# A change to a kernel

A Trainium2 kernel in Tile. Each change is traced through the code before it is run; then its result is given, and at the end why.

## The inputs

From the reference program:

~~~python
D_MODEL = 1024
BATCH = 1
SEQ = 512
DEPTH = 1
CONV_WIDTH = 512
CONV_K = 31
HGRN_HEADS = 4
HGRN_DK = 128
HGRN_DV = 128
HGRN_KW = HGRN_HEADS * HGRN_DK
HGRN_VW = HGRN_HEADS * HGRN_DV
CHUNK = 64
MEM_LEN = 256
XA_HEADS = 4
XA_HEAD_DIM = D_MODEL // XA_HEADS
N_GROUPS = 4
EXPERTS_PER_GROUP = 8
N_EXPERTS = N_GROUPS * EXPERTS_PER_GROUP
TOP_K = 2
D_FF = 512
EPS = 1e-6
ROUTER_BIAS_SCALE = 0.01
_COLS = (CONV_WIDTH, CONV_WIDTH, HGRN_KW, HGRN_KW, HGRN_VW, HGRN_VW, D_MODEL, D_MODEL)
IN_COLS = sum(_COLS)
SPLITS = [sum(_COLS[:i]) for i in range(1, len(_COLS))]
kernel_name = 'hybrid_conv_hgrn2_xattn_hmoe_layer'
_drawn_inputs = setup_inputs
def setup_inputs(seed: int = 0) -> dict:
    key = jax.random.key(seed)
    ks = iter(jax.random.split(key, 32))
    def nrm(shape, fan_in):
        return jax.random.normal(next(ks), shape, jnp.float32) * (fan_in ** -0.5)
    def gain(shape):
        return 1.0 + 0.02 * jax.random.normal(next(ks), shape, jnp.float32)
    def small(shape, scale):
        return scale * jax.random.normal(next(ks), shape, jnp.float32)
    L = DEPTH
    return {
        'x': jax.random.normal(next(ks), (BATCH, SEQ, D_MODEL), jnp.float32),
        'mem': jax.random.normal(next(ks), (BATCH, MEM_LEN, D_MODEL), jnp.float32),
        'norm_mix_g': gain((L, D_MODEL)),
        'w_in': nrm((L, D_MODEL, IN_COLS), D_MODEL),
        'conv_w': nrm((L, CONV_K, CONV_WIDTH), CONV_K),
        'conv_b': small((L, CONV_WIDTH), 0.02),
        'conv_ln_g': gain((L, CONV_WIDTH)),
        'conv_ln_b': small((L, CONV_WIDTH), 0.02),
        'conv_w_out': nrm((L, CONV_WIDTH, D_MODEL), CONV_WIDTH),
        'hgrn_lb_logits': small((L + 1, HGRN_KW), 0.5),
        'hgrn_onorm_g': gain((L, HGRN_DV)),
        'hgrn_w_out': nrm((L, HGRN_VW, D_MODEL), HGRN_VW),
        'w_mix_out': nrm((L, D_MODEL, D_MODEL), D_MODEL),
        'norm_xa_g': gain((L, D_MODEL)),
        'norm_mem_g': gain((L, D_MODEL)),
        'xa_w_q': nrm((L, D_MODEL, D_MODEL), D_MODEL),
        'xa_w_k': nrm((L, D_MODEL, D_MODEL), D_MODEL),
        'xa_w_v': nrm((L, D_MODEL, D_MODEL), D_MODEL),
        'xa_w_o': nrm((L, D_MODEL, D_MODEL), D_MODEL),
        'norm_ffn_g': gain((L, D_MODEL)),
        'router_group_w': nrm((L, D_MODEL, N_GROUPS), D_MODEL),
        'router_group_b': small((L, N_GROUPS), ROUTER_BIAS_SCALE),
        'router_expert_w': nrm((L, D_MODEL, N_EXPERTS), D_MODEL),
        'router_expert_b': small((L, N_EXPERTS), ROUTER_BIAS_SCALE),
        'moe_w_gate': nrm((L, N_EXPERTS, D_MODEL, D_FF), D_MODEL),
        'moe_w_up': nrm((L, N_EXPERTS, D_MODEL, D_FF), D_MODEL),
        'moe_w_down': nrm((L, N_EXPERTS, D_FF, D_MODEL), D_FF),
        'final_norm_g': gain((D_MODEL,)),
    }
def setup_inputs(seed=0):
    import zlib
    import numpy as np
    out = dict(_drawn_inputs(seed))
    spreads = {}
    factors = {'norm_mix_g': 3.029,
     'conv_b': 2.827,
     'conv_ln_g': 12.345,
     'conv_ln_b': 14.28,
     'hgrn_onorm_g': 5.244,
     'norm_xa_g': 8.0,
     'norm_mem_g': 4.897,
     'router_group_b': 44.264,
     'router_expert_b': 38.504,
     'final_norm_g': 9.73,
     'norm_ffn_g': 8.0}
    for name, (base, spread) in spreads.items():
        noise = np.random.default_rng([zlib.crc32(name.encode()), seed]).standard_normal(out[name].shape)
        drawn = base * np.exp(spread * noise) if base else spread * noise
        out[name] = jnp.asarray(drawn.astype(out[name].dtype))
    for name, factor in factors.items():
        out[name] = (out[name] * factor).astype(out[name].dtype)
    return out
~~~

## The kernel

This version passes the check below. Parts that the changes do not touch are left out, as marked.

~~~python
from contextlib import ExitStack
import numpy as np
import concourse.bacc as bacc
import concourse.bass as bass
import concourse.tile as tile
from concourse import bass_utils, mybir
from concourse._compat import with_exitstack
from concourse.bass import ds
F32 = mybir.dt.float32
F32R = mybir.dt.float32r
BF16 = mybir.dt.bfloat16
I32 = mybir.dt.int32
U8 = mybir.dt.uint8
AF = mybir.ActivationFunctionType
OP = mybir.AluOpType
# ... lines 16 to 21 left out
D = 1024
NB = 4
CW = 512
NH = 4
TAPS = 31
MEM = 256
# ... lines 28 to 45 left out
def free_size(ap):
    return int(np.prod(ap.shape[1:]))
def dve_cost(out, kw):
    return 60 + 1.05 * free_size(out)
def act_cost(out, kw):
    return 200 + 0.72 * free_size(out)
def no_cost(out, kw):
    return 0
# ... lines 54 to 60 stand in the diff
               hgrn_lb_logits, hgrn_onorm_g, hgrn_w_out, w_mix_out, norm_xa_g, norm_mem_g,
               xa_w_q, xa_w_k, xa_w_v, xa_w_o, norm_ffn_g, router_group_w, router_group_b,
               router_expert_w, router_expert_b, moe_w_gate, moe_w_up, moe_w_down, final_norm_g,
               out, dbg=None, upto=99):
    nc = tc.nc
    meters = [Meter(e, c) for e, c in ((nc.vector, dve_cost), (nc.scalar, act_cost), (nc.gpsimd, no_cost),
                                       (nc.tensor, pe_cost))]
    V, S, G, PE = meters
# ... lines 69 to 72 left out
    w_in, conv_w, conv_w_out = w_in[0], conv_w[0], conv_w_out[0]
# ... lines 74 to 76 left out
    const = ctx.enter_context(tc.tile_pool(name="const", bufs=1))
# ... lines 78 to 87 left out
    def bank(name):
        return psum.tile([128, 512], F32, name=name, tag="b")
    plan = []
    def plan_t(w, c0, ncols, nk):
        for c in range(c0, c0 + ncols, 256):
            for k in range(0, nk, 4):
                plan.append((w, k, 4, c, 256))
    def plan_n(w, c0, ncols):
        for c in range(c0, c0 + ncols, 512):
            for k in range(0, 8, 2):
                plan.append((w, k, 2, c, 512))
    raws, splits, used = [], [], [0]
    RAW, SPL, WIDE = 4, 3, 16
    extra = []
    def push_raw():
        i = len(raws)
        w, k, nk, c, n = plan[i]
        if i < WIDE:
            if i % 2 == 0:
                raws.append(unit("raw2"))
            else:
                raws.append(raws[i - 1])
# ... lines 110 to 115 left out
        raw = pool.tile([128, 1024], F32, name="raw", tag="raw", bufs=2)
        nc.sync.dma_start(out=raw.rearrange("p (k c) -> p k c", k=nk),
                          in_=w[k * 128:(k + nk) * 128, c:c + n].rearrange("(k p) c -> p k c", p=128))
        raws.append(raw)
    def push_split(lo_eng=None):
        i = len(splits)
        while len(raws) <= i:
            push_raw()
        nk = plan[i][2]
# ... lines 125 to 131 stand in the diff
            push_split()
        while len(raws) < min(i + (RAW if i >= WIDE else RAW + 2), len(plan)):
            push_raw()
        if extra:
            extra.pop(0)()
    def chunk(spl=SPL):
        i = used[0]
        used[0] += 1
# ... lines 140 to 142 left out
    done = set()
    def now():
        return max(m.clock for m in meters[:2])
# ... lines 146 to 163 left out
    def start_thread(gen):
        t = [gen, 0]
        threads.append(t)
        return t
    def until(name):
        while name not in done:
            yield -1
    def mm3(ps, a, b, start, stop):
        PE.matmul(ps, lhsT=a[0], rhs=b[0], start=start, stop=False)
        PE.matmul(ps, lhsT=a[0], rhs=b[1], start=False, stop=False)
        PE.matmul(ps, lhsT=a[1], rhs=b[0], start=False, stop=stop)
    def gemm_t(ncols, nk, act, n, evac, parts=1, mid=None):
        for c in range(0, ncols, 256):
            pss = [bank("pt") for _ in range(2)]
            ws = []
            for kh in range(nk // 4):
                ws.append(chunk(SPL if parts == 1 else 2))
                for f in range(2):
                    if parts == 1:
                        for kk in range(4):
                            k = kh * 4 + kk
                            mm3(pss[f][:, :n], [t[:, kk, f * 128:(f + 1) * 128] for t in ws[kh]], act(k),
                                k == 0, k == nk - 1)
                        if kh == nk // 4 - 1:
                            evac(c // 128 + f, pss[f][:, :n])
                    if f == 0:
                        pump()
                pump()
            if parts > 1:
                m = n // parts
                for q in range(parts):
                    for f in range(2):
                        for k in range(nk):
                            mm3(pss[f][:, q * m:(q + 1) * m],
                                [t[:, k % 4, f * 128:(f + 1) * 128] for t in ws[k // 4]],
                                [t[:, q * m:(q + 1) * m] for t in act(k)], k == 0, k == nk - 1)
                        if q == parts - 1:
                            evac(c // 128 + f, pss[f][:, :n])
                    if mid and q < parts - 1:
                        mid()
    def gemm_n(act, blocks, evac, stagger=False, mid=None):
        pss = [bank("pn") for _ in range(blocks)]
        def part(j, w, b):
            for kk in range(2):
                k = 2 * j + kk
                mm3(pss[b], [t[:, b * 128:(b + 1) * 128] for t in act(k)], [t[:, kk, :] for t in w],
                    k == 0, k == 7)
        for j in range(2 if stagger else 4):
            w = chunk()
            for b in range(blocks):
                part(j, w, b)
                if j == 3:
                    evac(b, pss[b])
            pump()
        if stagger:
            ws = [chunk(2), chunk(2)]
            for b in range(blocks):
                for j in range(2):
                    part(2 + j, ws[j], b)
                    if mid and j == 0:
                        mid(b)
                evac(b, pss[b])
                if b == blocks - 1:
                    ahead(used[0])
    plan_t(xa_w_k, 0, D, 8)
    plan_n(xa_w_v, 0, D)
# ... lines 230 to 235 left out
    plan_t(w_in, 5 * 512, 512, 8)
    plan_t(w_in, 6 * 512, 2 * D, 8)
    plan_t(hgrn_w_out, 0, D, 4)
    plan_t(conv_w_out, 0, D, 4)
    plan_n(w_mix_out, 0, D)
    plan_t(xa_w_q, 0, D, 8)
    plan_n(xa_w_o, 0, D)
# ... lines 243 to 249 stand in the diff
    gmix = q4("gmix")
# ... lines 251 to 256 stand in the diff
        a = ca[:, cat[0]:cat[0] + n]
        cat[0] += n
        assert cat[0] <= 1024
        return a
# ... lines 261 to 266 stand in the diff
    identr = const.tile([128, 128], F32R, name="identr")
    V.tensor_copy(out=identr, in_=ident)
    onesr = const.tile([128, 128], F32R, name="onesr")
    V.tensor_copy(out=onesr, in_=ones)
    st = const.tile([128, 96], F32, name="st")
    def rsqrt(ssq, y, t, n, iters=3):
        V.tensor_scalar(ssq, ssq, 1.0 / n, EPS, op0=OP.mult, op1=OP.add)
        V.tensor_scalar(y.bitcast(I32), ssq.bitcast(I32), 1, None, op0=OP.arith_shift_right)
        V.tensor_scalar(y.bitcast(I32), y.bitcast(I32), -1.0, float(0x5F3759DF), op0=OP.mult, op1=OP.add)
        for _ in range(iters):
            V.scalar_tensor_tensor(t, y, -0.5, ssq, op0=OP.mult, op1=OP.mult)
            V.tensor_tensor(out=t, in0=t, in1=y, op=OP.mult)
            V.scalar_tensor_tensor(y, t, 1.5, y, op0=OP.add, op1=OP.mult)
    def act_pair(name, dt=F32R):
        hi = [unit(name + "h", dt) for _ in range(2)]
        lo = [unit(name + "l", dt) for _ in range(2)]
        hv, lv = ([t.rearrange("p (k t) -> p k t", k=4) for t in s] for s in (hi, lo))
        return hv, lv
    def taker(pair):
        return lambda k: (pair[0][k // 4][:, k % 4, :], pair[1][k // 4][:, k % 4, :])
    def transposed(src, k0, dst_h, dst_l):
        ps = bank("px")
        for k in range(4):
            PE.transpose(ps[:, k * 128:(k + 1) * 128], src[:, (k0 + k) * 128:(k0 + k + 1) * 128], ident)
        pv = ps.rearrange("p (k t) -> p k t", k=4)
# ... lines 292 to 326 stand in the diff
        return vecs[:, vec_at[name] + i:vec_at[name] + i + n]
    hT = act_pair("h")
    act_h = taker(hT)
    fa = carve(12)
    hv = carve(8)
    masks = carve(256).bitcast(U8).rearrange("p (l t) -> p l t", l=8)
    reset = carve(256).bitcast(BF16)
    trib = const.tile([128, 128], BF16, name="trib")
    onesb = const.tile([128, 128], BF16, name="onesb")
    it1 = const.tile([128, 128], F32, name="it1")
    dn = const.tile([128, 32], F32, name="dn")
    e_row = const.tile([128, 32], F32, name="e_row")
    e_col = const.tile([128, 1], I32, name="e_col")
    wr = const.tile([128, 8, 36], F32, name="wr")
    br = const.tile([128, 36], F32, name="br")
    gfn = const.tile([128, 8], F32, name="gfn")
    Mb = const.tile([128, 4, 32], BF16, name="Mb")
    ids = const.tile([1, 32], I32, name="ids")
# ... lines 345 to 356 stand in the diff
            for k2 in range(2):
                sl = slice(b * 128, (b + 1) * 128)
                transposed(t, k2 * 4, hT[0][k2][:, :, sl], hT[1][k2][:, :, sl])
        yield
        pv = bank("pv")
        PE.transpose(pv[:, :128], rows, ident)
        PE.transpose(pv[:, 128:256], trows, ident)
        V.tensor_copy(out=vecs, in_=pv[:, :32])
        V.tensor_copy(out=taps, in_=pv[:, 128:128 + TAPS * 4])
        lbe = tmp[:, 384:400]
        V.tensor_tensor(out=lbe[:, 8:12], in0=vec("lb0", 0, 4), in1=vec("lb1", 0, 4), op=OP.max)
        V.tensor_tensor(out=lbe[:, 0:4], in0=vec("lb0", 0, 4), in1=lbe[:, 8:12], op=OP.subtract)
        V.tensor_tensor(out=lbe[:, 4:8], in0=vec("lb1", 0, 4), in1=lbe[:, 8:12], op=OP.subtract)
        S.activation(lbe[:, 0:8], lbe[:, 0:8], AF.Exp)
        V.tensor_tensor(out=lbe[:, 12:16], in0=lbe[:, 0:4], in1=lbe[:, 4:8], op=OP.add)
# ... lines 372 to 378 left out
        prow, pcol = tmp[:, 512:640].bitcast(I32), tmp[:, 640:768].bitcast(I32)
        G.iota(prow, pattern=[[1, 128]], base=0, channel_multiplier=0)
        G.iota(pcol, pattern=[[0, 128]], base=0, channel_multiplier=1)
        xr = tmp[:, 768:896].bitcast(I32)
        V.tensor_tensor(out=xr, in0=pcol, in1=prow, op=OP.bitwise_xor)
        V.tensor_tensor(out=trib, in0=prow, in1=pcol, op=OP.is_ge)
        caus, half = tmp[:, 896:1024], tmp[:, 1024:1152]
        V.tensor_tensor(out=caus, in0=prow, in1=pcol, op=OP.is_gt)
# ... lines 387 to 390 left out
        V.tensor_copy(out=masks[:, 7, :], in_=ident)
        V.memset(reset, 1.0)
        for b in range(NB):
# ... lines 394 to 398 left out
        nc.scalar.dma_start(out=br[:, 4:36], in_=router_expert_b.to_broadcast([128, 32]))
        nc.scalar.dma_start(out=gfn, in_=norm_ffn_g[0].rearrange("(p k) -> p k", k=8))
        V.memset(onesb, 1.0)
        G.iota(it1, pattern=[[1, 128]], base=1, channel_multiplier=0, allow_small_or_imprecise_dtypes=True)
        G.iota(dn, pattern=[[-1, 32]], base=32, channel_multiplier=0, allow_small_or_imprecise_dtypes=True)
        G.iota(e_row, pattern=[[1, 32]], base=0, channel_multiplier=0, allow_small_or_imprecise_dtypes=True)
        G.iota(e_col, pattern=[[0, 1]], base=0, channel_multiplier=1)
        V.tensor_tensor(out=wr, in0=wr, in1=vec("ffn", 0, 8)[:, :, None].to_broadcast([128, 8, 36]), op=OP.mult)
# ... lines 407 to 415 stand in the diff
    Vn2 = [side("Vn").rearrange("p (b v) -> p b v", b=2) for _ in range(2)]
    Vn = [Vn2[b // 2][:, b % 2, :] for b in range(NB)]
    gemm_n(act_h, NB, lambda b, ps: S.copy(out=Vn[b], in_=ps))
    cum, kT, qT = u4("cum"), u4("kT"), u4("qT")
    def ev_f(i, ps):
        S.activation(cum[:, i, :], ps, AF.Tanh, scale=0.5)
        V.tensor_scalar(kT[:, i, :], cum[:, i, :], fa[:, 4 + i:5 + i], fa[:, i:i + 1], op0=OP.mult, op1=OP.add)
        V.tensor_scalar(cum[:, i, :], cum[:, i, :], fa[:, i:i + 1], fa[:, 8 + i:9 + i], op0=OP.mult, op1=OP.add)
    gemm_t(512, 8, act_h, T, ev_f)
    def ev_silu2(dst, name):
        def ev(i, ps):
            S.activation(dst[:, i, :], ps, AF.Tanh, scale=0.5)
            V.scalar_tensor_tensor(dst[:, i, :], dst[:, i, :], 1.0, ps, op0=OP.add, op1=OP.mult)
            if i == 3:
                done.add(name)
# ... lines 431 to 433 left out
    def hgrn_state():
# ... lines 435 to 437 left out
        for b in range(NB):
            po = bank("po")
            for h in range(NH):
                sl = slice(h * 128, (h + 1) * 128)
                PE.matmul(po[:, sl], lhsT=ST[:, b, sl], rhs=Vn[b][:, sl], start=True, stop=b == 0)
                if b:
                    PE.matmul(po[:, sl], lhsT=qe[:, h, b * 128:(b + 1) * 128], rhs=hs[:, h, :],
                              start=False, stop=True)
            if b < NB - 1:
                pk = bank("pk")
                for h in range(NH):
                    PE.transpose(pk[:, h * 128:(h + 1) * 128], ke[:, h, b * 128:(b + 1) * 128], ident)
                kn = q4("kn")[:, :512]
                S.copy(out=kn, in_=pk)
                yield now()
                pst = bank("pst")
                for h in range(NH):
                    sl = slice(h * 128, (h + 1) * 128)
                    PE.matmul(pst[:, sl], lhsT=kn[:, sl], rhs=Vn[b][:, sl], start=True, stop=True)
# ... lines 457 to 462 left out
            S.copy(out=oN[:, b, :], in_=po)
            yield now()
        ssq, y, t = st[:, 16:32], st[:, 32:48], st[:, 48:64]
        sq = q4("sq")
        for b in range(NB):
            for h in range(NH):
                S.activation(sq[:, :128], oN[:, b, h * 128:(h + 1) * 128], AF.Square,
                             accum_out=ssq[:, b * 4 + h:b * 4 + h + 1])
        yield
        rsqrt(ssq, y, t, 4 * 128)
        V.tensor_scalar(y, y, 0.5, None, op0=OP.mult)
        yield
        for b in range(NB):
            ov = oN[:, b, :].rearrange("p (h v) -> p h v", h=4)
            V.tensor_tensor(out=ov, in0=ov, in1=y[:, b * 4:b * 4 + 4, None].to_broadcast([128, 4, 128]), op=OP.mult)
            yield now()
        yield from until("g")
        ohl.extend((u4("oh", F32R), u4("ol", F32R)))
        for h in range(NH):
            ps = bank("pot")
            for b in range(NB):
                PE.transpose(ps[:, b * 128:(b + 1) * 128], oN[:, b, h * 128:(h + 1) * 128], ident)
            V.scalar_tensor_tensor(gT[:, h, :], ps, vec("on", 0), gT[:, h, :], op0=OP.mult, op1=OP.mult)
            S.activation(ohl[0][:, h, :], gT[:, h, :], AF.Copy, scale=0.5)
            V.scalar_tensor_tensor(ohl[1][:, h, :], gT[:, h, :], 0.5, ohl[0][:, h, :].bitcast(F32),
                                   op0=OP.mult, op1=OP.subtract)
            yield
    def hgrn_scores():
# ... lines 491 to 497 left out
        G.memset(ST, 0.0)
        def scores(li, left, right, at):
            for b in range(NB):
                yield at
                ps = bank("psc")
                for h in range(NH):
                    PE.matmul(ps[:, h * 128:(h + 1) * 128], lhsT=left[:, h, b * 128:(b + 1) * 128],
# ... lines 505 to 509 left out
        for li, m in enumerate(LEVELS):
# ... lines 511 to 513 left out
            V.tensor_tensor(out=zv[:, :, 0, :], in0=mid, in1=cv[:, :, 0, :], op=OP.subtract)
            V.tensor_tensor(out=zv[:, :, 1, :], in0=cv[:, :, 1, :], in1=mid, op=OP.subtract)
            S.activation(z, z, AF.Exp)
            yield
            if prev is None:
                yield from until("q")
            else:
                yield from scores(li - 1, prev, prev, at)
            V.tensor_tensor(out=zv[:, :, 0, :], in0=zv[:, :, 0, :], in1=kv[:, :, 0, :], op=OP.mult)
            V.tensor_tensor(out=zv[:, :, 1, :], in0=zv[:, :, 1, :], in1=qv[:, :, 1, :], op=OP.mult)
            at = now()
            yield
            prev = z
        yield from scores(7, kT, qT, 0)
# ... lines 528 to 534 left out
        V.tensor_tensor(out=kevb, in0=cvb[:, :, 127:128].to_broadcast([128, 16, 128]), in1=cvb, op=OP.subtract)
        S.activation(ke, ke, AF.Exp)
        yield from scores(6, prev, prev, at)
        V.tensor_copy(out=elast, in_=qe.rearrange("p c (n t) -> p (c n) t", t=128)[:, :, 127])
        V.tensor_tensor(out=qe, in0=qe, in1=qT, op=OP.mult)
        yield
        V.tensor_tensor(out=ke, in0=ke, in1=kT, op=OP.mult)
        yield now()
        yield from hgrn_state()
    t_sc = start_thread(hgrn_scores())
    gemm_t(512, 8, act_h, T, ev_silu2(qT, "q"))
    uT = u4("uT")
    chl = []
    def col_sum(pair, name):
        ps = bank(name)
        for c in range(4):
            for j in range(2):
                PE.matmul(ps, lhsT=onesr, rhs=pair[j][:, c, :], start=c + j == 0, stop=c == 3 and j == 1)
        return ps
    def conv():
        cv = u4("cv")
        for c in range(4):
            def tap(t):
                return taps[:, t * 4 + c:t * 4 + c + 1]
            yield from until(("u", c))
            V.tensor_scalar(uT[:, c, :], uT[:, c, :], 0.5, None, op0=OP.mult)
            V.tensor_scalar(cv[:, c, :], uT[:, c, :], tap(TAPS - 1), vec("cb", c), op0=OP.mult, op1=OP.add)
            for t in range(TAPS - 1):
                s = TAPS - 1 - t
# ... lines 564 to 568 left out
        def split_col(src, c):
            S.copy(out=chl[0][:, c, :], in_=src[:, c, :])
            G.tensor_tensor(out=chl[1][:, c, :], in0=src[:, c, :], in1=chl[0][:, c, :].bitcast(F32), op=OP.subtract)
        for c in range(4):
            split_col(cv, c)
            yield now() + 2000
        pmu = col_sum(chl, "pmu")
        mu = q4("mu")[:, :512]
        S.activation(mu, pmu, AF.Copy, scale=1.0 / CW)
        yield
        sq = u4("sq")
        for c in range(4):
            V.tensor_tensor(out=cv[:, c, :], in0=cv[:, c, :], in1=mu, op=OP.subtract)
            S.activation(sq[:, c, :], cv[:, c, :], AF.Square)
            split_col(sq, c)
            yield now() + 2000
# ... lines 585 to 588 left out
        V.tensor_copy(out=v, in_=pvar)
        yield
        V.tensor_scalar(v, v, 1.0 / CW, EPS, op0=OP.mult, op1=OP.add)
        V.tensor_scalar(y.bitcast(I32), v.bitcast(I32), 1, None, op0=OP.arith_shift_right)
        V.tensor_scalar(y.bitcast(I32), y.bitcast(I32), -1.0, float(0x5F3759DF), op0=OP.mult, op1=OP.add)
        yield
        for _ in range(3):
# ... lines 596 to 599 left out
        for c in range(4):
            V.tensor_tensor(out=cv[:, c, :], in0=cv[:, c, :], in1=y, op=OP.mult)
            S.activation(sq[:, c, :], cv[:, c, :], AF.Tanh, scale=hv[:, c:c + 1], bias=hv[:, 4 + c:5 + c])
            V.tensor_scalar(cv[:, c, :], cv[:, c, :], hv[:, c:c + 1], hv[:, 4 + c:5 + c], op0=OP.mult, op1=OP.add)
            V.scalar_tensor_tensor(cv[:, c, :], sq[:, c, :], 1.0, cv[:, c, :], op0=OP.add, op1=OP.mult)
# ... lines 605 to 608 left out
    for c in range(2):
        def ev_cg(i, ps):
            S.activation(uT[:, 2 * c + i, :], ps, AF.Tanh, scale=0.5)
        def ev_ca(i, ps):
            V.scalar_tensor_tensor(uT[:, 2 * c + i, :], uT[:, 2 * c + i, :], 1.0, ps, op0=OP.add, op1=OP.mult)
            done.add(("u", 2 * c + i))
        gemm_t(256, 8, act_h, T, ev_cg)
        gemm_t(256, 8, act_h, T, ev_ca)
    gT = u4("gT")
    gemm_t(512, 8, act_h, T, ev_silu2(gT, "g"))
# ... lines 619 to 622 left out
    def ev_gate(i, ps):
# ... lines 624 to 626 left out
        S.activation(gates[w][i // 4][:, i % 4, :], ps, AF.Tanh, scale=0.5)
    gemm_t(2 * D, 8, act_h, T, ev_gate)
# ... lines 629 to 631 left out
        V.scalar_tensor_tensor(t, t, 1.0, ps, op0=OP.add, op1=OP.mult)
    gemm_t(D, 4, lambda k: (ohl[0][:, k, :], ohl[1][:, k, :]), T, ev_rec)
    drain()
    mT = act_pair("m")
    def ev_conv(i, ps):
        t0, t1 = (gates[w][i // 4][:, i % 4, :] for w in range(2))
        V.scalar_tensor_tensor(t0, t0, 1.0, ps, op0=OP.add, op1=OP.mult)
        V.tensor_tensor(out=t0, in0=t0, in1=t1, op=OP.add)
        h, l = (mT[j][i // 4][:, i % 4, :] for j in range(2))
        S.copy(out=h, in_=t0)
        G.tensor_tensor(out=l, in0=t0, in1=h.bitcast(F32), op=OP.subtract)
    gemm_t(D, 4, lambda k: (chl[0][:, k, :], chl[1][:, k, :]), T, ev_conv)
    gxa = q4("gxa")
    nc.sync.dma_start(out=gxa, in_=norm_xa_g.to_broadcast([128, D]))
    h2T = act_pair("h2")
    def resid(b, c, ps, half, col):
        t = xs[:, b, c * 512:(c + 1) * 512]
        V.scalar_tensor_tensor(t, ps, half, t, op0=OP.mult, op1=OP.add)
        sq = q4("sq")
        S.activation(sq[:, :512], t, AF.Square, accum_out=st[:, col + 4 * c + b:col + 4 * c + b + 1])
    xg = [unit("xg").rearrange("p (b d) -> p b d", b=NB) for _ in range(2)]
# ... lines 653 to 655 left out
    def h2_piece(b, c):
        sl = slice(b * 128, (b + 1) * 128)
        transposed(xg[c][:, b, :], 0, h2T[0][c][:, :, sl], h2T[1][c][:, :, sl])
    def h2_first():
        for b in range(NB):
            gained(b, 0, G)
        yield now() + 1500
        for b in range(NB):
            h2_piece(b, 0)
            yield now()
    gemm_n(taker(mT), NB, lambda b, ps: resid(b, 0, ps, 0.5, 64))
# ... lines 667 to 673 left out
    gemm_n(taker(mT), NB, ev_mix, stagger=True, mid=mid_mix)
    drain()
    dump("x1", xs)
    rq, nrq = st[:, 80:84], st[:, 84:88]
    def rest_of_h2():
        h2_piece(3, 1)
        V.tensor_tensor(out=st[:, 64:68], in0=st[:, 64:68], in1=st[:, 68:72], op=OP.add)
        rsqrt(st[:, 64:68], rq, st[:, 72:76], D)
        V.tensor_scalar(nrq, rq, -1.0 / 16.0, None, op0=OP.mult)
        V.tensor_scalar(rq, rq, 1.0 / 16.0, None, op0=OP.mult)
    mx, sm = st[:, 0:16], st[:, 16:32]
# ... lines 685 to 687 left out
    def scores(h, q2):
        Ps = unit("P").rearrange("p (b m) -> p b m", b=4)
        for b2 in range(2):
            ps = bank("psc")
            for j in range(2):
                b = b2 * 2 + j
                for k in range(2):
                    PE.matmul(ps[:, j * 256:(j + 1) * 256], lhsT=q2[:, k, b * 128:(b + 1) * 128],
                              rhs=keyT[:, h * 2 + k, :], start=k == 0, stop=k == 1)
# ... lines 697 to 700 left out
            for j in range(2):
                b = b2 * 2 + j
                S.activation(Ps[:, b, :256], pv3[:, j, :], AF.Exp, scale=rq[:, b:b + 1],
                             bias=mx[:, a + j:a + j + 1], accum_out=sm[:, a + j:a + j + 1])
        V.reciprocal(sm[:, h * 4:h * 4 + 4], sm[:, h * 4:h * 4 + 4])
        V.tensor_tensor(out=Ps[:, :, :256], in0=Ps[:, :, :256],
                        in1=sm[:, h * 4:h * 4 + 4, None].to_broadcast([128, 4, 256]), op=OP.mult)
        return Ps
    def probs_t(h, Ps):
        PT[h] = q4("PT").rearrange("p (c t) -> p c t", c=2)
        for mc in range(2):
            ps = bank("ppt")
            for b in range(NB):
                PE.transpose(ps[:, b * 128:(b + 1) * 128], Ps[:, b, mc * 128:(mc + 1) * 128], ident)
            if mc:
                V.tensor_copy(out=PT[h][:, mc, :], in_=ps)
            else:
                S.copy(out=PT[h][:, mc, :], in_=ps)
    def pv_out(h):
        for k in range(2):
            i = h * 2 + k
            ps = bank("pot")
            for mc in range(2):
                PE.matmul(ps, lhsT=valN[:, mc, i * 128:(i + 1) * 128], rhs=PT[h][:, mc, :], start=mc == 0, stop=mc == 1)
            hi, lo = (oT[j][i // 4][:, i % 4, :] for j in range(2))
            S.copy(out=hi, in_=ps)
            V.tensor_tensor(out=lo, in0=ps, in1=hi.bitcast(F32), op=OP.subtract)
    Ps = {}
    for h in range(NH):
        q2 = q4("q2").rearrange("p (k t) -> p k t", k=2)
        def ev_q(i, ps):
            if i:
                V.tensor_copy(out=q2[:, i, :], in_=ps)
            else:
                S.copy(out=q2[:, i, :], in_=ps)
        if h:
            gemm_t(256, 8, act_q, T, ev_q)
        else:
            gemm_t(256, 8, act_q, T, ev_q, parts=2, mid=rest_of_h2)
# ... lines 740 to 757 left out
    def segments(p):
        res, s0 = [], 0
        for j, (o, cap) in enumerate(blocks[p]):
            off = 0
            while off < cap:
                n = 32 if s0 % 64 or cap - off < 64 else 64
                res.append((s0, n, j, off))
# ... lines 765 to 778 left out
    def loader():
        for p, blk in enumerate(blocks):
            for w in range(3):
                loaded[p, w] = [[] for _ in blk]
                for i in range(2):
                    for j, (o, cap) in enumerate(blk):
                        if o >= NST and eidx[o] is None:
                            eidx[o] = nc.values_load(ids[0:1, o:o + 1], engines=[SP], min_val=0, max_val=NE - 1)
                        loaded[p, w][j].append(load_unit(expert_src(w, o), i, "w" + "gud"[w]))
# ... lines 788 to 793 left out
    hn = [unit("hn").rearrange("p (b d) -> p b d", b=2) for _ in range(2)]
    hb0 = unit("hb").rearrange("p (k t) -> p k t", k=4)
    for t in (*hn, hb0):
        G.memset(t[:, 0, 0:1], 0.0)
    def hblk(b):
        return hn[b // 2][:, b % 2, :]
    for i in range(2, 10, 2):
        extra.append(lambda i=i: load_ahead(i))
    gemm_n(taker(oT), NB, lambda b, ps: resid(b, 0, ps, 1.0, 32))
    plT, pl = bank("plT"), bank("pl")
# ... lines 804 to 815 left out
    def x2_t(b, half):
        ps = bank("px")
        for k in range(4):
            PE.transpose(ps[:, k * 128:(k + 1) * 128], xs[:, b, (half * 4 + k) * 128:(half * 4 + k + 1) * 128], ident)
        return ps
    def half0():
        for b in range(NB):
            ps = x2_t(b, 0)
            V.tensor_copy(out=hb0[:, :, b * 128:(b + 1) * 128], in_=ps.rearrange("p (k t) -> p k t", k=4))
            yield now()
        for k in range(4):
            PE.matmul(plT[:36, :], lhsT=wr[:, k, :], rhs=hb0[:, k, :], start=k == 0, stop=False, skip_group_check=True)
    def turned(b):
        ps = x2_t(b, 1)
        hb1[b] = q4("hb1")
        S.copy(out=hb1[b][:, 0:512], in_=ps)
    def logits(b):
        sl = slice(b * 128, (b + 1) * 128)
        for k in range(4):
            PE.matmul(plT[:36, sl], lhsT=wr[:, 4 + k, :], rhs=hb1[b][:, k * 128:(k + 1) * 128], start=False,
                      stop=k == 3, skip_group_check=True)
        S.copy(out=hb1[b][:36, 512:640], in_=plT[:36, sl])
    def logits_back(b):
        PE.transpose(pl[:, b * 36:(b + 1) * 36], hb1[b][:36, 512:640], ident[:36, :36])
    def factor(b0, n):
        s0, s1, s2 = (st[:, c + b0:c + b0 + n] for c in (32, 36, 40))
        V.tensor_tensor(out=s0, in0=s0, in1=s1, op=OP.add)
        rsqrt(s0, s1, s2, D)
    def normed(b, eng):
        perm = xs[:, b, :].rearrange("p (q k) -> p k q", k=8)
        h = hblk(b).rearrange("p (k q) -> p k q", k=8)
        if eng is S:
            S.activation(h, perm, AF.Copy, scale=st[:, 36 + b:37 + b])
        else:
            eng.tensor_scalar(h, perm, st[:, 36 + b:37 + b], None, op0=OP.mult)
# ... lines 851 to 858 left out
        V.tensor_reduce(out=v, in_=vals, axis=AX.X, op=OP.max)
        yield
        V.tensor_tensor(out=t, in0=vals, in1=v[:, :, None].to_broadcast([128, nb, n]), op=OP.is_equal)
        yield
        V.tensor_tensor(out=t, in0=t, in1=dn[:, None, :n].to_broadcast([128, nb, n]), op=OP.mult)
        yield
        V.tensor_reduce(out=k, in_=t, axis=AX.X, op=OP.max)
        yield
        V.tensor_tensor(out=sel[:, s], in0=t, in1=k[:, :, None].to_broadcast([128, nb, n]), op=OP.is_equal)
        yield
    def route(b0, nb):
        s = slice(b0, b0 + nb)
        for b in range(b0, b0 + nb):
            V.scalar_tensor_tensor(lg[:, b, :], pl[:, b * 36:(b + 1) * 36], st[:, 36 + b:37 + b], br,
# ... lines 873 to 875 left out
        yield from first_max(gl[:, s], 4, gm, gsel, s)
        V.tensor_scalar(gsel[:, s], gsel[:, s], 1.0, BIG, op0=OP.subtract, op1=OP.mult)
        yield
        V.tensor_tensor(out=em.rearrange("p b (g e) -> p b g e", g=4), in0=em.rearrange("p b (g e) -> p b g e", g=4),
                        in1=gsel[:, s, :, None].to_broadcast([128, nb, 4, 8]), op=OP.add)
        yield
        yield from first_max(em, 32, v0, m0, s)
        V.scalar_tensor_tensor(em, m0[:, s], -4.0 * BIG, em, op0=OP.mult, op1=OP.add)
        yield
        yield from first_max(em, 32, v1, m1, s)
        V.tensor_tensor(out=Mb[:, s], in0=m0[:, s], in1=m1[:, s], op=OP.add)
    ro = route(0, 2)
    def go_on(n):
        for _ in range(n):
# ... lines 890 to 907 left out
    gemm_n(taker(oT), NB, ev_o, stagger=True, mid=mid_o)
    turned(3)
    normed(0, S)
    normed(1, G)
# ... lines 912 to 917 left out
    normed(3, G)
    load_ahead(14)
    dump("x2", xs)
    if upto < 2:
        for b in range(NB):
            nc.sync.dma_start(out=out[b * 128:(b + 1) * 128, :], in_=xs[:, b, :])
        return
    ppos = bank("ppos")
    def positions(b):
        for b2 in range(b + 1):
            PE.matmul(ppos[:, b * 32:(b + 1) * 32], lhsT=trib if b2 == b else onesb, rhs=Mb[:, b2, :],
# ... lines 929 to 931 left out
    for _ in route(2, 2):
# ... lines 933 to 935 left out
    V.tensor_tensor(out=PC[:, :, 0:32], in0=ppos[:, :128].rearrange("p (b e) -> p b e", b=4), in1=Mb, op=OP.mult)
    OHt, XTt = {}, {}
    def one_hot(p, pc):
        OH = pool.tile([128, 1024], F32, name="OH", tag="raw", bufs=2)[:, :512].rearrange("p (b s) -> p b s", b=4)
# ... lines 940 to 947 left out
    def gather(OH):
        XT = side("XT").rearrange("p (k s) -> p k s", k=8)
        for k in range(8):
            if k % 4 == 0:
                ps = bank("pd")
            sl = slice(k % 4 * 128, k % 4 * 128 + 128)
            for b in range(NB):
                PE.matmul(ps[:, sl], lhsT=hblk(b)[:, k * 128:(k + 1) * 128], rhs=OH[:, b, :],
                          start=b == 0, stop=b == NB - 1)
# ... lines 957 to 962 left out
    for b in range(NB):
        PE.matmul(ppos[:, 128:160], lhsT=onesb, rhs=Mb[:, b, :], start=b == 0, stop=b == NB - 1)
    pcnt = bank("pcnt")
    for b in range(NB):
        for j in range(2):
            PE.matmul(pcnt[j * 32:(j + 1) * 32, :1], lhsT=Mb[:, b, :], rhs=onesb[:, :1], start=b == 0, stop=b == NB - 1)
    kc = const.tile([64, 8], F32, name="kc")
    R2 = const.tile([64, 64], F32, name="R2")
    def weights_and_order():
        V.tensor_tensor(out=gex, in0=gl, in1=gm[:, :, None].to_broadcast([128, 4, 4]), op=OP.subtract)
        S.activation(gex, gex, AF.Exp)
        ex, c0, c1 = rt(4), rt(4), rt(4)
        V.tensor_tensor(out=ex, in0=v1, in1=v0, op=OP.subtract)
        S.activation(ex, ex, AF.Exp)
        V.tensor_reduce(out=gs, in_=gex, axis=AX.X, op=OP.add)
        V.scalar_tensor_tensor(c0, ex, 1.0, gs, op0=OP.add, op1=OP.mult)
        V.reciprocal(c0, c0)
        V.tensor_tensor(out=c1, in0=c0, in1=ex, op=OP.mult)
        V.tensor_tensor(out=PC[:, :, 32:64], in0=m0, in1=c0[:, :, None].to_broadcast([128, 4, 32]), op=OP.mult)
        V.tensor_tensor(out=tmp32, in0=m1, in1=c1[:, :, None].to_broadcast([128, 4, 32]), op=OP.mult)
        V.tensor_tensor(out=PC[:, :, 32:64], in0=PC[:, :, 32:64], in1=tmp32, op=OP.add)
# ... lines 984 to 986 left out
        V.tensor_copy(out=kc[:, 0:1], in_=kc[:, 6:7].bitcast(I32))
        V.tensor_scalar(krow, ppos[:, 128:160], 32.0, 32.0, op0=OP.mult, op1=OP.add)
        V.tensor_tensor(out=krow, in0=krow, in1=e_row, op=OP.subtract)
# ... lines 990 to 992 left out
        V.tensor_tensor(out=kc[:, 1:2], in0=kc[:, 1:2], in1=kc[:, 0:1], op=OP.subtract)
        V.tensor_scalar(kc[:, 2:3], kc[:, 0:1], float(NST), 1e6, op0=OP.is_lt, op1=OP.mult)
        V.tensor_tensor(out=kc[:, 2:3], in0=kc[:, 2:3], in1=kc[:, 0:1], op=OP.subtract)
        V.tensor_tensor(out=kc[:, 1:2], in0=kc[:, 1:2], in1=kc[:, 2:3], op=OP.max)
        V.tensor_scalar(krk[:64], krow[:64], kc[:, 1:2], 0.0, op0=OP.is_gt, op1=OP.add, accum_out=kc[:, 4:5])
        V.memset(R2, 0.0)
        for j in range(2):
            sl = slice(j * 32, (j + 1) * 32)
            V.tensor_scalar(R2[sl, sl], e_row[sl, :], kc[sl, 4:5], None, op0=OP.is_equal)
        V.tensor_copy(out=kc[:, 5:6], in_=pcnt[:64, :1])
    def ordered():
        pid = bank("pid")
        PE.matmul(pid[0:1, 0:32], lhsT=kc[0:32, 0:1], rhs=R2[0:32, 0:32], start=True, stop=True)
        PE.matmul(pid[0:1, 32:64], lhsT=kc[0:32, 5:6], rhs=R2[0:32, 0:32], start=True, stop=True)
        V.tensor_copy(out=ids, in_=pid[0:1, 0:32])
        pct = bank("pct")
        for b in range(NB):
            PE.transpose(pct[:64, b * 128:(b + 1) * 128], PC[:, b, :], ident)
        pcs = q4("pcs")
        S.copy(out=pcs[:64, :512], in_=pct[:64, :])
        ppc = bank("ppc")
        for b in range(NB):
            PE.matmul(ppc[:, b * 64:(b + 1) * 64], lhsT=pcs[:64, b * 128:(b + 1) * 128], rhs=R2, start=True, stop=True)
        V.tensor_copy(out=PCo, in_=ppc[:, :256].rearrange("p (b e) -> p b e", b=4))
        return pid
    def past_caps(pid):
# ... lines 1019 to 1024 left out
        V.tensor_tensor(out=crow, in0=pid[0:1, 32:64], in1=capr, op=OP.subtract)
        for i in range(4):
            V.tensor_scalar(nx[:, i, :], crow, float(128 * i), None, op0=OP.is_gt)
        V.tensor_tensor(out=nx[:, 0:2, :], in0=nx[:, 0:2, :], in1=nx[:, 2:4, :], op=OP.add)
        V.tensor_tensor(out=nex, in0=nx[:, 0, :], in1=nx[:, 1, :], op=OP.add)
# ... lines 1030 to 1032 left out
        jt, to, tb, tc_ = (tf[:, i * NTL:(i + 1) * NTL] for i in range(4))
        V.tensor_copy(out=jt, in_=e_row[0:1, :NTL])
        V.tensor_tensor(out=dv, in0=endx[:, None, :].to_broadcast([1, NTL, 32]),
                        in1=jt[:, :, None].to_broadcast([1, NTL, 32]), op=OP.is_le)
        V.tensor_reduce(out=to, in_=dv, axis=AX.X, op=OP.add)
        V.tensor_scalar(to, to, float(NE - 1), None, op0=OP.min)
        V.tensor_tensor(out=dv, in0=dv, in1=nex[:, None, :].to_broadcast([1, NTL, 32]), op=OP.mult)
        V.tensor_reduce(out=tb, in_=dv, axis=AX.X, op=OP.add)
        V.tensor_tensor(out=tb, in0=jt, in1=tb, op=OP.subtract)
        V.tensor_scalar(tb, tb, 128.0, None, op0=OP.mult)
        V.tensor_tensor(out=dv, in0=to[:, :, None].to_broadcast([1, NTL, 32]),
                        in1=e_row[0:1, None, :].to_broadcast([1, NTL, 32]), op=OP.is_equal)
        V.tensor_tensor(out=dv, in0=dv, in1=capr[:, None, :].to_broadcast([1, NTL, 32]), op=OP.mult)
        V.tensor_reduce(out=tc_, in_=dv, axis=AX.X, op=OP.add)
        V.tensor_tensor(out=tb, in0=tb, in1=tc_, op=OP.add)
        V.tensor_copy(out=tli[:, 0:2 * NTL], in_=tf[:, NTL:3 * NTL])
        V.tensor_copy(out=tli[:, 2 * NTL:], in_=endx[:, NE - 1:NE])
    acc = xs
    Y, OHT, WS = {}, {}, {}
    def turned_oh(OH):
        ps = bank("pst")
        for b in range(NB):
            PE.transpose(ps[:, b * 128:(b + 1) * 128], OH[:, b, :], ident)
        oht = q4("oht", F32R)[:, :512]
        S.copy(out=oht, in_=ps)
        return oht
    def sides(p):
# ... lines 1060 to 1065 left out
        pw = bank("pw")
        for b in range(NB):
            PE.matmul(pw[:, 0:n], lhsT=OH[:, b, :], rhs=wc[:, b, 0:n], start=b == 0, stop=b == NB - 1)
# ... lines 1069 to 1072 left out
    def proj(p, which):
        ws = loaded[p, which]
        XT = XTt[p]
        ps = bank("pg")
        for k in range(8):
            for s0, n, j, off in segments(p):
                w = ws[j][k // 4].rearrange("p (k c) -> p k c", k=4)[:, k % 4, :]
                PE.matmul(ps[s0:s0 + n, :], lhsT=XT[:, k, s0:s0 + n], rhs=w, start=k == 0, stop=k == 7)
        return ps
    def hidden(sg, hd, n=128):
        ph = bank("ph")
        for k in range(4):
            PE.transpose(ph[:, k * n:(k + 1) * n], sg[:n, k::4], ident[:n, :n])
        S.copy(out=hd[:, :4 * n], in_=ph[:, :4 * n])
    def weighted(pys, wsl, n=128):
        yh, yl = q4("yh", F32R, "wh"), q4("yl", F32R, "wl")
        for hf in range(2):
            sl = slice(hf * 512, (hf + 1) * 512)
            S.activation(yh[:n, sl], pys[hf][:n], AF.Copy, scale=wsl[:n])
            V.scalar_tensor_tensor(yl[:n, sl], pys[hf][:n], wsl[:n], yh[:n, sl].bitcast(F32),
                                   op0=OP.mult, op1=OP.subtract)
        return yh[:n], yl[:n]
    def down(p, hd):
        nw = slots(p)
        ws = loaded[p, 2]
        pys = [bank("py") for _ in range(2)]
        for k in range(4):
            for hf in range(2):
                for s0, n, j, off in segments(p):
                    w = ws[j][k // 2].rearrange("p (k c) -> p k c", k=2)[:, k % 2, hf * 512:(hf + 1) * 512]
                    PE.matmul(pys[hf][s0:s0 + n, :], lhsT=hd[:, k * nw + s0:k * nw + s0 + n], rhs=w,
                              start=k == 0, stop=k == 3)
        return weighted(pys, WS[p], nw)
    def combine(oht, y, after=None):
        for b in range(NB):
            for hf in range(2):
                ps = bank("pc")
                sl = slice(hf * 512, (hf + 1) * 512)
                for i in range(2):
                    PE.matmul(ps, lhsT=oht[:y[i].shape[0], b * 128:(b + 1) * 128], rhs=y[i][:, sl], start=i == 0, stop=i == 1)
                V.tensor_tensor(out=acc[:, b, sl], in0=ps, in1=acc[:, b, sl], op=OP.add)
# ... lines 1114 to 1116 left out
    nc.scalar.dma_start(out=gfin, in_=final_norm_g[None, :].to_broadcast([128, D]))
# ... lines 1118 to 1121 left out
    def past_block(j):
# ... lines 1123 to 1126 left out
        G.iota(it6[:, :640], pattern=[[1, 640]], base=1, channel_multiplier=0, allow_small_or_imprecise_dtypes=True)
        pj = pool.tile([128, 8], F32, name="pj", tag="wsl", bufs=6)
        V.tensor_copy(out=pj[:, 0:4, None], in_=PCo[:, :, ds(oj, 1)])
        V.tensor_copy(out=pj[:, 4:8, None], in_=PCo[:, :, ds(oj + 32, 1)])
        OH = pool.tile([128, 1024], F32, name="OH", tag="raw", bufs=2)[:, :512].rearrange("p (b s) -> p b s", b=4)
        V.tensor_tensor(out=OH, in0=it6[:, ds(bj, 128)][:, None, :].to_broadcast([128, 4, 128]),
                        in1=pj[:, 0:4, None].to_broadcast([128, 4, 128]), op=OP.is_equal)
# ... lines 1134 to 1139 left out
        V.tensor_copy(out=wsl[:, 0:1], in_=pw[:, :1])
# ... lines 1141 to 1150 left out
        V.tensor_tensor(out=sg, in0=proj1(1), in1=sg, op=OP.mult)
# ... lines 1152 to 1172 left out
        V.tensor_tensor(out=sg[:n], in0=pu[:n], in1=sg[:n], op=OP.mult)
# ... lines 1174 to 1183 left out
    def last(b, hf):
        sl = slice(hf * 512, (hf + 1) * 512)
        t = q4("sq")
        S.activation(t[:, :512], acc[:, b, sl], AF.Square, accum_out=st[:, 4 * hf + b:4 * hf + b + 1])
        G.tensor_tensor(out=acc[:, b, sl], in0=acc[:, b, sl], in1=gfin[:, sl], op=OP.mult)
    combine(OHT[nblk - 1], Y[nblk - 1], last)
    V.tensor_tensor(out=st[:, 0:4], in0=st[:, 0:4], in1=st[:, 4:8], op=OP.add)
# ... lines 1191 to 1201 left out
def kernel(**inputs):
    nc = bacc.Bacc("TRN2", target_bir_lowering=False, num_devices=1)
    arrays, aps = {}, []
    for name in INPUTS:
        a = np.ascontiguousarray(inputs[name])
        arrays[f"in_{name}_dram"] = a
        aps.append(nc.dram_tensor(f"in_{name}_dram", a.shape, mybir.dt.from_np(a.dtype), kind="ExternalInput").ap())
# ... lines 1209 to 1213 left out
~~~

## The check

Each version is built for the chip and then run in the instruction-level simulator with its race detector on. The run must end, and the outputs must be finite and agree with the reference within bounds. A version can fail by a data race, a semaphore race, a deadlock, NaN or inf, wrong values, a read of memory that it has not written, or a refusal by the build. The simulator fills memory that was never written with NaN and refuses most reads of bytes that still belong to an earlier tile. Tile gives a tile its slot at its first write; tiles of one tag take their slots in the order in which the code first writes them, while other ready work may be reordered; a deadlock over slots is found when the kernel is built. The race detector takes semaphore waits and drains, with what follows from them, as order. Queue order serves between TensorE's matmuls and transposes, except in the row-tile case below; on another engine it does not order a compute instruction's write after an earlier compute instruction's read, whatever the distance. It also counts as data races, when nothing orders them, two engines on one PSUM bank and 32-partition quadrant, reads included; two matmuls from different row tiles of one tiling mode into one bank and quadrant; and two Pool instructions in which different Q7 cores both read or both write the same 16 partitions, the cores being counted from each operand's start partition. A wait on an engine's compute instruction covers its earlier compute instructions. Most reads of SBUF or PSUM bytes last written under another tensor's name are refused, padding included.

## Change 1, to the kernel above

~~~diff
--- before.py
+++ after.py
@@ -54,7 +54,7 @@
 def pe_cost(out, kw):
     n = free_size(out)
     if kw.get("lhsT") is not None and kw["lhsT"].dtype == F32R:
-        return max(213, 0.42 * n)
+        return 0.42 * n if n >= 256 else 213
     return 1.68 * n if kw.get("lhsT") is not None else 110
 @with_exitstack
 def tile_layer(ctx, tc, x, mem, norm_mix_g, w_in, conv_w, conv_b, conv_ln_g, conv_ln_b, conv_w_out,
@@ -125,7 +125,7 @@
         hi, lo = q4("wh", F32R, "wh"), q4("wl", F32R, "wl")
         raw = raws[i][:, i % 2 * 1024:][:, :1024] if i < WIDE else raws[i]
         S.copy(out=hi, in_=raw)
-        (lo_eng or G).tensor_tensor(out=lo, in0=raw, in1=hi.bitcast(F32), op=OP.subtract)
+        (lo_eng or (V if i < WIDE and i % 2 else G)).tensor_tensor(out=lo, in0=raw, in1=hi.bitcast(F32), op=OP.subtract)
         splits.append(tuple(t.rearrange("p (k c) -> p k c", k=nk) for t in (hi, lo)))
     def ahead(i, spl=SPL):
         while len(splits) < min(i + spl, len(plan)):
@@ -243,7 +243,7 @@
     xs = keep.tile([128, NB, D], F32, name="xs")
     memx = unit("memx").rearrange("p (b d) -> p b d", b=2)
     grow = q4("grow")
-    nc.scalar.dma_start(out=grow[0:1, :], in_=norm_mem_g)
+    nc.scalar.dma_start(out=grow[:8, :128], in_=norm_mem_g[0].rearrange("(r p) -> r p", p=128))
     for b in range(2):
         nc.sync.dma_start(out=memx[:, b, :], in_=mem[b * 128:(b + 1) * 128, :])
         push_raw()
@@ -251,6 +251,7 @@
     extra.append(lambda: nc.sync.dma_start(out=gmix, in_=norm_mix_g.to_broadcast([128, D])))
     for b in range(NB):
         extra.append(lambda b=b: nc.sync.dma_start(out=xs[:, b, :], in_=x[b * 128:(b + 1) * 128, :]))
+    extra.append(lambda: done.add("x"))
     ca = q4("ca")
     cat = [0]
     def carve(n, dt=F32):
@@ -261,6 +262,8 @@
     tmp = unit("tmp")
     ones = tmp[:, 0:128]
     V.memset(ones, 1.0)
+    rows, trows = tmp[:, 128:256], tmp[:, 256:384]
+    G.memset(tmp[:, 128:384], 0.0)
     ident = const.tile([128, 128], F32, name="ident")
     G.affine_select(ident, ones, pattern=[[1, 128]], compare_op=OP.is_equal, fill=0.0, base=0,
                     channel_multiplier=-1)
@@ -292,35 +295,38 @@
         S.copy(out=dst_h, in_=pv)
         V.tensor_tensor(out=dst_l, in0=pv, in1=dst_h.bitcast(F32), op=OP.subtract)
     memT = [unit("memT", F32R).rearrange("p (k t) -> p k t", k=8) for _ in range(2)]
-    gb = [bank("gb") for _ in range(2)]
-    for c in range(2):
-        PE.matmul(gb[c], lhsT=ones[0:1, :], rhs=grow[0:1, c * 512:(c + 1) * 512], start=True, stop=True)
+    gmem = tmp[:, 1152:1160]
+    pg = bank("pg")
+    PE.transpose(pg[:, :8], grow[:8, :128], ident[:8, :8])
+    V.tensor_copy(out=gmem, in_=pg[:, :8])
     sq = [q4("sq") for _ in range(2)]
+    S.activation(sq[0], memx[:, 0, :], AF.Square, accum_out=st[:, 64:65])
+    push_split(V)
+    for k in range(8):
+        if k % 2 == 0:
+            ps = bank("px")
+        pk = ps[:, k % 2 * 256:k % 2 * 256 + 256]
+        for b in range(2):
+            PE.transpose(pk[:, b * 128:(b + 1) * 128], memx[:, b, k * 128:(k + 1) * 128], ident)
+        S.activation(memT[0][:, k, :], pk, AF.Copy, scale=gmem[:, k:k + 1])
+        V.scalar_tensor_tensor(memT[1][:, k, :], pk, gmem[:, k:k + 1], memT[0][:, k, :].bitcast(F32),
+                               op0=OP.mult, op1=OP.subtract)
+    S.activation(sq[1], memx[:, 1, :], AF.Square, accum_out=st[:, 65:66])
+    rsqrt(st[:, 64:66], st[:, 66:68], st[:, 68:70], D)
+    diag, rmem = (tmp[:, c:c + 256] for c in (1280, 1536))
     for b in range(2):
-        S.activation(sq[b], memx[:, b, :], AF.Square, accum_out=st[:, 64 + b:65 + b])
-    for b in range(2):
-        rsqrt(st[:, 64 + b:65 + b], st[:, 66 + b:67 + b], st[:, 68 + b:69 + b], D)
-        for c in range(2):
-            t = memx[:, b, c * 512:(c + 1) * 512]
-            V.scalar_tensor_tensor(t, t, st[:, 66 + b:67 + b], gb[c], op0=OP.mult, op1=OP.mult)
-    push_split(V)
-    for b in range(2):
-        for k2 in range(2):
-            sl = slice(b * 128, (b + 1) * 128)
-            transposed(memx[:, b, :], k2 * 4, memT[0][:, k2 * 4:k2 * 4 + 4, sl], memT[1][:, k2 * 4:k2 * 4 + 4, sl])
+        V.tensor_scalar(diag[:, b * 128:(b + 1) * 128], ident, st[:, 66 + b:67 + b], None, op0=OP.mult)
     def act_m(k):
         return memT[0][:, k, :], memT[1][:, k, :]
-    rows, trows = tmp[:, 128:256], tmp[:, 256:384]
-    V.memset(rows, 0.0)
-    vec_at, at = {}, 0
+    vec_at, at, small = {}, 0, []
     for name, ap, n in (("cb", conv_b[0], 4), ("lng", conv_ln_g[0], 4), ("lnb", conv_ln_b[0], 4),
                         ("lb0", hgrn_lb_logits[0], 4), ("lb1", hgrn_lb_logits[1], 4), ("on", hgrn_onorm_g[0], 1),
                         ("ffn", norm_ffn_g[0], 8)):
-        nc.sync.dma_start(out=rows[at:at + n, :], in_=ap.rearrange("(r p) -> r p", p=128))
+        small.append((rows[at:at + n, :], ap.rearrange("(r p) -> r p", p=128)))
         vec_at[name] = at
         at += n
-    V.memset(trows, 0.0)
-    nc.sync.dma_start(out=trows[:TAPS * 4, :], in_=conv_w.rearrange("t (c p) -> (t c) p", p=128))
+    small.append((trows[:TAPS * 4, :], conv_w.rearrange("t (c p) -> (t c) p", p=128)))
+    extra.append(lambda: [nc.sync.dma_start(out=a, in_=b) for a, b in small])
     vecs = carve(32)
     taps = carve(TAPS * 4)
     def vec(name, i, n=1):
@@ -345,12 +351,14 @@
     PCo = const.tile([128, 4, 64], F32, name="PCo")
     tli = const.tile([1, 2 * NTL + 1], I32, name="tli")
     def prepare():
-        for b in range(NB):
-            yield 14000 + 3000 * b
+        yield from until("x")
+        yield 20000
+        for b in range(NB):
             sq = q4("sq")
             S.activation(sq, xs[:, b, :], AF.Square, accum_out=st[:, b:b + 1])
-            yield now()
-            rsqrt(st[:, b:b + 1], st[:, 4 + b:5 + b], st[:, 8 + b:9 + b], D)
+        rsqrt(st[:, 0:4], st[:, 4:8], st[:, 8:12], D)
+        yield now() + 2500
+        for b in range(NB):
             t = q4("xn")
             V.scalar_tensor_tensor(t, xs[:, b, :], st[:, 4 + b:5 + b], gmix, op0=OP.mult, op1=OP.mult)
             yield now()
@@ -407,9 +415,17 @@
     keyT = unit("keyT").rearrange("p (k t) -> p k t", k=8)
     valN = unit("valN").rearrange("p (b d) -> p b d", b=2)
     start_thread(prepare())
-    gemm_t(D, 8, act_m, MEM, lambda i, ps: S.copy(out=keyT[:, i, :], in_=ps))
+    def ev_key(i, ps):
+        if i == 0:
+            pr = bank("pr")
+            PE.matmul(pr[:, :256], lhsT=ones, rhs=diag, start=True, stop=True)
+            V.tensor_copy(out=rmem, in_=pr[:, :256])
+        V.tensor_tensor(out=keyT[:, i, :], in0=ps, in1=rmem, op=OP.mult)
+    def ev_val(b, ps):
+        S.activation(valN[:, b, c * 512:(c + 1) * 512], ps, AF.Copy, scale=st[:, 66 + b:67 + b])
+    gemm_t(D, 8, act_m, MEM, ev_key)
     for c in range(2):
-        gemm_n(act_m, 2, lambda b, ps: S.copy(out=valN[:, b, c * 512:(c + 1) * 512], in_=ps))
+        gemm_n(act_m, 2, ev_val)
     drain()
     def u4(name, dt=F32):
         return unit(name, dt).rearrange("p (c t) -> p c t", c=4)
~~~

### Trace

1. Hunks in order.
 - `pe_cost`: Python clock estimate only; F32R matmuls with n >= 256 now cost 0.42n.
 - `push_split`: odd splits below WIDE subtract on V instead of G; tags wh, wl.
 - `grow`: the gain is loaded as 8 rows of 128 instead of one row.
 - `extra`: an entry adds "x" to `done`; later, one entry issues all small loads.
 - `tmp`: `rows` and `trows` are zeroed on G at columns 128:384.
 - memory norm: raw memory is transposed and scaled by `gmem`; the row factor moves to `diag` and `rmem`; bank `pg`, two-k `px` banks, st 64:70.
 - `prepare`: waits for "x", then one rsqrt over four columns.
 - `ev_key`, `ev_val`: apply the row factor at evacuation; bank `pr`.

2. Algebra of the memory norm. `PE.transpose(pg[:, :8], grow[:8, :128], ident[:8, :8])` takes [8,128] to [128,8], so `gmem[p,k]` is gain k*128+p. For k=0 the block puts features 0..127 on partitions and tokens 0..255 in `pk`. For k=3 the offset is 256 in the second bank, with features 384..511; for k=7, features 896..1023. `scale=gmem[:, k:k + 1]` therefore matches feature for feature. The lo part is pk times the same gain minus hi. The key projection contracts only features, so a per-token factor may come out afterwards.

3. Is the factor laid on the right axis? The key output has tokens in the free dimension. `diag[:, b*128:(b+1)*128]` is ident times st[:, 66+b], so column j of block b holds r_b[j] on partition j alone. `PE.matmul(pr[:, :256], lhsT=ones, rhs=diag...)` sums over partitions and gives r at every partition and token: [128,256], the shape of `ps`. For values, tokens are partitions and `scale=st[:, 66 + b:67 + b]` is right. Its `c` is the loop variable of the enclosing function, and `gemm_n` calls the evac inside that trip: c=0 writes 0:512, c=1 writes 512:1024.

4. Is `rmem` written before its first read? The evac order is c=0 f=0 first, so i=0 writes `pr`, copies to `rmem`, then multiplies. i=1..7 only read. `diag` was written by V before the gemm. Both operands of the `pr` matmul are F32. The later multiply has one PSUM input and one SBUF input, which is legal by the Trainium skill's PSUM page (at most one PSUM tensor on VectorE).

5. Columns of `tmp`: ones 0:128, rows 128:256, trows 256:384, lbe 384:400, prow 512:640, pcol 640:768, xr to 896, caus to 1024, half to 1152, gmem 1152:1160, diag 1280:1536, rmem 1536:1792. A unit carries 2048 floats (memx is 2 x 1024), so 1792 fits. Lines 372 to 378 and 387 to 390 are left out; the printed names do not reach 1152.

6. PSUM. Could k=1 transposes into the second half of a `px` bank collide with S or V reading the first half? Tile serializes two engines on one bank within a tensor, and S against V likewise. No accumulation is open in these banks, so clearing bits by a start matmul harms nothing. The 8-row transpose has its own bank `pg`; the next owner of that bank follows the V copy's release. While `pr` lives, two `pt` banks are held, and the earlier `px` banks have their readers already in the program before it. No cycle of banks appears.

7. Can the small loads come after the transposes that read them? The append order is gmix, x0..x3, done "x", small: seven entries, one per `ahead`. With one `ahead` per chunk, "x" is set at chunk 6 and the loads are issued at chunk 7. `prepare` must pass `until("x")`, `yield 20000`, the `now() + 2500` wait, four block trips, and a further `yield` before `PE.transpose(pv[:, :128], rows, ident)`. The pump body (146 to 163) is left out. The new cost per key chunk is 24 x 107.5 = 2580, so six chunks give about 15500 of PE clock, below 20000. A pass of the time gate falls near chunk 8 if PE is the clock. The `now() + 2500` wait also puts the read past chunk 7. The order holds on the printed lines.

8. Initialization of those rows. `G.memset(tmp[:, 128:384], 0.0)` covers both blocks on all partitions; the loads then overwrite rows at 0..28 of `rows` and 124 rows of `trows`. The DMA writes after the memset are a tracked write-after-write on one tile. The transposes of 128 x 128 read no unwritten byte. `grow` is read only in its loaded [8,128] corner.

9. `prepare`. Four `sq` tiles are write-only scratch, each releasing at once. Column b of st 0:4 is filled before `rsqrt(st[:, 0:4], st[:, 4:8], st[:, 8:12], D)`, whose ranges are disjoint. Its y column is 4+b, as read by the `xn` product. `xs` loads were all traced before "x", so the reads depend on them. `drain()` comes after 16 chunks, so "x" is set and `until` ends.

10. st 64:70. Squares fill 64 and 65, y lands in 66:68, scratch in 68:70. Value evacuations read 66 and 67 before the later residual writes at 64 onward, which Tile orders as write after read. `sq[1]` is first written after `sq[0]`, in allocation order.

11. Slots. Does a later `prepare` hold units into a cycle? `tmp` lived through prepare before and still does; hT's four units are written later, when most of the eight raw2 units have been split: at chunk 8 raws reach about 14 and splits about 11, leaving about two live. memx retires after its Square and transposes, before keyT's first write. Pressure at hT's first write is no higher than for the earlier start. The slot count is not printed.

12. The odd split on V reads the same raw and hi as on G, so only the engine changes, and V may write F32R there as `push_split(V)` does. Two SBUF inputs start at partition 0, so no quadrant differs.

13. Weighing: the riskiest new access is the read of `rows` after the deferred small loads, closed by the seventh `extra` entry ahead of the yields and the 20000 gate. Next comes `rmem` across `tmp`, closed by the column table apart from left-out lines. No fault was reached; the forecast is that the version passes.

Verdict before the run: it passes the check (chance of passing: 82 in 100).

### Result

The version passed the check.

## Why change 1 passed

A near version read memory that it had not written, or went out of bounds:

~~~text
RuntimeError: Attempt to read data for sbuf tensor xs_69 (id: 6) accessed memory that's uninitialized
~~~

From that version to this one:

~~~diff
--- before.py
+++ after.py
@@ -55,5 +55,5 @@
     n = free_size(out)
     if kw.get("lhsT") is not None and kw["lhsT"].dtype == F32R:
-        return max(213, 0.42 * n)
+        return 0.42 * n if n >= 256 else 213
     return 1.68 * n if kw.get("lhsT") is not None else 110
 @with_exitstack
@@ -252,4 +252,5 @@
     for b in range(NB):
         extra.append(lambda b=b: nc.sync.dma_start(out=xs[:, b, :], in_=x[b * 128:(b + 1) * 128, :]))
+    extra.append(lambda: done.add("x"))
     ca = q4("ca")
     cat = [0]
@@ -351,4 +352,5 @@
     tli = const.tile([1, 2 * NTL + 1], I32, name="tli")
     def prepare():
+        yield from until("x")
         yield 20000
         for b in range(NB):
~~~

The easiest place to break was the read `S.activation(sq, xs[:, b, :], AF.Square, ...)` in `prepare`. The new loop takes all four blocks in one step, while the loads of `xs` are traced late: `extra` holds `gmix`, then one load per block, and `ahead` pops one entry per call.

The near version had only `yield 20000` in front of that read. Its run stopped on uninitialized memory in `xs_69`, so a read of `xs` came before a load that should fill it. `yield from until("x")` now holds the generator until `extra.append(lambda: done.add("x"))` has run. That entry stands behind the four loads in the list, so they are traced first, and Tile then makes the reads depend on them. The rule comes from the code and the message: for a read, Tile tracks a dependency only on a write already traced.

Likely mechanics: the old cost charged 213 for each F32R matmul with n = 256, or 24 x 213 = 5112 a chunk. If `pump` follows the PE clock and each chunk pops one entry, 20000 is passed in the fourth chunk, when only `gmix` and blocks 0 to 2 have been popped. At 107.52, or about 2580 a chunk, the gate opens later. No run separates the cost change from `until`, but `until` closes the read whatever the clock says.

On a chip. No chip run of this version is shown, and a pass in the simulator leaves that open.

The trace in hindsight. Step 9 decided it: "`xs` loads were all traced before "x"" names the protection that the near version lacked. Step 13 put the greatest risk on `rows`; the near run shows that `xs` was a read that really broke, and step 9 had closed it.

Step 7 rests on the left-out body of `pump` and on one `ahead` per chunk. Its 24 x 107.5 = 2580 and six chunks at about 15500 recount correctly. Steps 5 and 11 also lean on left-out lines or an unprinted slot count. The pass settles, for the simulator's check, the doubts over `rows`, the `tmp` columns and the slots.

To carry over. When a generator's reads depend on loads issued from a deferred list, check that a flag set behind those loads in the same list gates the reads; an estimated-clock gate such as `yield 20000` does not guarantee that the loads were traced.
